# A change to a kernel

A Trainium2 kernel in Tile. Each change is traced through the code before it is run; then its result is given, and at the end why.

## The inputs

From the reference program:

~~~python
D_MODEL = 2048
BATCH = 1
SEQ = 256
DEPTH = 1
MLSTM_WIDTH = D_MODEL // 2
MLSTM_HEADS = 4
MLSTM_V_DIM = MLSTM_WIDTH // MLSTM_HEADS
MLSTM_QK_DIM = MLSTM_V_DIM // 2
MLSTM_CHUNK = 64
CONV_WIDTH = 4
S5_WIDTH = D_MODEL - MLSTM_WIDTH
S5_GROUP = 16
S5_GROUPS = S5_WIDTH // S5_GROUP
S5_STATE = 64
DT_MIN = 1e-3
DT_MAX = 1e-1
D_MIX = MLSTM_WIDTH + S5_WIDTH
QK_COLS = 2 * MLSTM_HEADS * MLSTM_QK_DIM
V_COLS = MLSTM_HEADS * MLSTM_V_DIM
O_COLS = MLSTM_WIDTH
GATE_COLS = MLSTM_HEADS
IN_COLS = QK_COLS + V_COLS + O_COLS + 2 * GATE_COLS + S5_WIDTH
D_FF = ((8 * D_MODEL // 3 + 255) // 256) * 256
EPS = 1e-6
kernel_name = "macaron_mlstm_s5_hybrid"
~~~

The reference program's inputs, by name, type and shape:

~~~text
x: float32 [1, 256, 2048]
ffn1_norm: float32 [1, 2048]
ffn1_w1: float32 [1, 2048, 5632]
ffn1_w3: float32 [1, 2048, 5632]
ffn1_w2: float32 [1, 5632, 2048]
mix_norm: float32 [1, 2048]
w_in: float32 [1, 2048, 4104]
conv_w: float32 [1, 4, 1024]
conv_b: float32 [1, 1024]
b_i: float32 [1, 4]
b_f: float32 [1, 4]
mlstm_norm: float32 [1, 1024]
lam_re: float32 [1, 64, 64]
lam_im: float32 [1, 64, 64]
log_dt: float32 [1, 64]
b_re: float32 [1, 64, 64, 16]
b_im: float32 [1, 64, 64, 16]
c_re: float32 [1, 64, 16, 64]
c_im: float32 [1, 64, 16, 64]
d_skip: float32 [1, 64, 16]
w_glu: float32 [1, 1024, 1024]
b_glu: float32 [1, 1024]
w_out: float32 [1, 2048, 2048]
ffn2_norm: float32 [1, 2048]
ffn2_w1: float32 [1, 2048, 5632]
ffn2_w3: float32 [1, 2048, 5632]
ffn2_w2: float32 [1, 5632, 2048]
final_norm: float32 [2048]
~~~

## The kernel

This version passes the check below. Parts that the changes do not touch are left out, as marked.

~~~python
from contextlib import ExitStack
import concourse.bass as bass
import concourse.tile as tile
from concourse import mybir
from concourse._compat import with_exitstack
from concourse.masks import make_identity
F32 = mybir.dt.float32
F32R = mybir.dt.float32r
AF = mybir.ActivationFunctionType
ALU = mybir.AluOpType
AX = mybir.AxisListType
PSUM = bass.MemoryType.PSUM
DRAM = bass.MemoryType.DRAM
P = 128
S = 256
TT = S // P
D = 2048
DFF = 5632
KD = D // P
NC = 512
KK = 2
FCH = DFF // NC
HALVES = (6, 5)
H = 4
DV = 256
L = 64
NCK = S // L
QK0, V0, O0, U0 = 0, 1024, 2048, 3080
GATE0 = 3072
GW = 36
NPAIR = 32
NJ = 8
HC = S // 2
EPS = 1e-6
S5_RATE = 0.69
AHEAD = 2
WIDE = 1088
WARM = 8
MORE_WARM = 4
MAGIC = 12582912.0
# ... lines 41 to 43 left out
TWO_PI = 6.283185307179586476925286766559
def _two_pi_parts():
    import math
    parts, rest = [], TWO_PI
    for bits in (8, 8, 8):
        e = math.floor(math.log2(abs(rest)))
        step = 2.0 ** (e - bits + 1)
        part = math.trunc(rest / step) * step
        parts.append(part)
        rest -= part
    parts.append(rest + 2.4492935982947064e-16)
    return parts
class _Layer:
    def __init__(self, ctx, tc, a, out):
        self.ctx, self.tc, self.nc, self.a, self.out = ctx, tc, tc.nc, a, out
        self.hooks = []
        self.bg = []
        self.rate = 1
        self.credit = 0
        self.steps = self.plan()
        self.ahead = []
    def pool(self, name, bufs=1, space=None, ctx=None):
        kw = {"space": space} if space is not None else {}
        if space is None:
            kw["reuse_waits"] = "tile"
        return (ctx or self.ctx).enter_context(self.tc.tile_pool(name=name, bufs=bufs, **kw))
    def after(self, steps, fn):
        self.hooks.append([steps, fn])
# ... lines 72 to 84 left out
    def drain_bg(self):
        while self.bg:
            self.bg.pop(0)()
    def bank(self):
        return self.tp.tile([P, 512], F32, name="tpb")
    def pair(self):
        return [self.acc.tile([P, 512], F32, name="accb") for _ in range(TT)]
    def plan(self):
        steps = []
        def add(name, ks, c0, n=NC):
            steps.extend((name, k, KK, c0, n) for k in ks[::KK])
        def ffn(l):
            c0 = 0
            for n in HALVES:
                for c in range(c0, c0 + n):
                    add(f"ffn{l}_w1", range(KD), c * NC)
                    add(f"ffn{l}_w3", range(KD), c * NC)
                for o in range(3 if l == 2 and c0 else 4):
                    add(f"ffn{l}_w2", range(4 * c0, 4 * (c0 + n)), o * NC)
                c0 += n
# ... lines 105 to 123 left out
    def weights(self, name, k, kk, c0, n):
        while self.steps and len(self.ahead) <= AHEAD:
            step = self.steps.pop(0)
            self.ahead.append((step, self.fetch(*step)))
        step, w = self.ahead.pop(0)
        assert step == (name, k, kk, c0, n), (step, name, k, kk, c0, n)
        return w
    def fetch(self, name, k, kk, c0, n):
        nc = self.nc
        view = self.wview(name)
        raw = self.wraw.tile([P, KK * NC], F32, name="wraw")[:, :kk * n]
        nc.sync.dma_start(out=raw.rearrange("p (k n) -> p k n", n=n), in_=view[:, k:k + kk, c0:c0 + n])
        hi = self.whi.tile([P, KK * NC], F32R, name="whi")[:, :kk * n]
        nc.scalar.copy(hi, raw)
        lo = self.wlo.tile([P, KK * NC], F32R, name="wlo")[:, :kk * n]
        nc.vector.tensor_sub(lo, raw, hi.bitcast(F32))
        return hi.rearrange("p (k n) -> p k n", n=n), lo.rearrange("p (k n) -> p k n", n=n)
    def step_tok(self, acc, xs, part, w, n, first, last):
# ... lines 142 to 144 left out
        for kk, (k, _) in enumerate(part):
# ... lines 146 to 152 left out
        for t, x, wt in todo:
# ... lines 154 to 156 left out
            seen.add(t)
    def gemm_tok(self, acc, xs, view, ks, c0, n, first=True, last=True):
        for i in range(0, len(ks), KK):
            part = ks[i:i + KK]
            w = self.weights(view, part[0][1], len(part), c0, n)
            self.step_tok(acc, xs, part, w, n, first and i == 0, last and i + KK >= len(ks))
            self.tick()
    def start(self, acc, view, gain):
        W = lambda i: self.weights(view, i * KK, KK, 0, NC)
        M = lambda i, w: self.step_tok(acc, self.xs, [(i * KK, 0), (i * KK + 1, 0)], w, NC, i == 0, i == 7)
        T = lambda c, halves=(0, 1): self.transpose_x(c, gain, halves)
        ET = mybir.EngineType
# ... lines 169 to 185 left out
    def gemm_ch(self, acc, xs, view, nk, c0):
        nc = self.nc
        for k0 in range(0, nk, KK):
# ... lines 189 to 198 left out
            for kk in range(KK):
                xh, xl = xs(k0 + kk)
                sp = k0 + kk == nk - 1
                for nt in range(4):
                    nc.tensor.matmul(o(nt), lhsT=wl[:, kk, ns(nt)], rhs=xh, start=False, stop=sp, **kw)
            self.tick()
    def wview(self, name):
        return self.a[name][0].rearrange("(k p) n -> p k n", p=P)
    def setup(self):
# ... lines 208 to 217 left out
        self.dram = self.ctx.enter_context(self.tc.tile_pool(name="s5dram", bufs=1, space=DRAM))
        self.acc = self.ctx.enter_context(self.tc.tile_pool(name="acc", bufs=4, space=PSUM))
        self.tp = self.ctx.enter_context(self.tc.tile_pool(name="tp", bufs=4, space=PSUM))
        c = self.const
        self.x = [self.xp.tile([P, TT, NC], F32, name=f"x{i}") for i in range(4)]
        xin = self.a["x"][0].rearrange("(t p) n -> p t n", p=P)
        vec0 = self.s5p.tile([KD, P], F32, name="vec0", tag="s5k0")
        nc.sync.dma_start(out=vec0, in_=self.a["ffn1_norm"][0].rearrange("(k p) -> k p", p=P))
        self.load_x = lambda i, a=0, b=NC: nc.sync.dma_start(out=self.x[i][:, :, a:b],
                                                             in_=xin[:, :, i * NC + a:i * NC + b])
        idle = self.junkp.tile([P, NC + 112], F32, name="junk")[:, :NC]
# ... lines 229 to 231 left out
        self.ident = c.tile([P, P], F32, name="ident")
        make_identity(nc, self.ident)
        self.ones = c.tile([P, P], F32, name="ones")
        nc.vector.memset(self.ones, 1.0)
        nc.scalar.activation(self.ones[:, 0:1], self.ones[:, 0:1], AF.Square)
        self.mhalf = c.tile([P, 72], F32, name="mhalf")[:, :8]
        nc.vector.memset(self.mhalf, -0.5)
        self.cols0 = c.tile([P, KD], F32, name="cols0")
        b = self.bank()
        nc.tensor.transpose(b[:, :KD], vec0, self.ident[:KD, :KD])
        nc.vector.tensor_copy(self.cols0, b[:, :KD])
        rows = 16 + 16 + 32 + 8 * 4
        vecs = self.s5p.tile([rows, P], F32, name="vecs", tag="s5k0")
# ... lines 245 to 258 left out
        self.cols = c.tile([P, rows], F32, name="cols")
        def late():
            b = self.bank()
            nc.tensor.transpose(b[:, :rows], vecs, self.ident[:rows, :rows])
            nc.vector.tensor_copy(self.cols, b[:, :rows])
            w = where["b_glu"]
            nc.vector.tensor_scalar(self.cols[:, w:w + 8], self.cols[:, w:w + 8], 0.5, None, op0=ALU.mult)
            w = where["mlstm_norm"]
            nc.vector.tensor_scalar(self.cols[:, w:w + 8], self.cols[:, w:w + 8], 0.5, None, op0=ALU.mult)
        self.after(6, late)
        self.col = lambda name, i: self.cols[:, where[name] + i:where[name] + i + 1]
        self.gcol = c.tile([GW, 1], F32, name="gcol")
# ... lines 271 to 273 left out
        self.wgr = c.tile([P, KD, 2 * H], F32, name="wgr")
    def warm(self, n):
        b = self.bank()
        for i in range(n):
            self.tc.keep_in_program_order(self.nc.tensor.matmul(
                b, lhsT=self.idle[:, :P], rhs=self.idle, start=True, stop=True))
    def new_xT(self):
        self.xh = [None] * 4
        self.xl = [None] * 4
        self.ss = self.small.tile([P, TT, 5], F32, name="ss")
    def square(self, dst, src):
        junk = self.junkp.tile([P, NC], F32, name="junk")[:, :src.shape[-1]]
        return self.nc.scalar.activation(junk, src, AF.Square, accum_out=dst)
    def sumsq(self, c):
        for t in range(TT):
            self.square(self.ss[:, t, c:c + 1], self.x[c][:, t, :])
    def transpose_x(self, c, gain, halves=(0, 1)):
        nc = self.nc
        if halves[0] == 0:
            self.xh[c] = self.xTp.tile([P, 4, S], F32R, name=f"xh{c}")
            self.xl[c] = self.xTp.tile([P, 4, S], F32R, name=f"xl{c}")
        xh, xl = self.xh[c], self.xl[c]
        for half in halves:
            b = self.bank()
            for i in range(2):
                kt = half * 2 + i
                for t in range(TT):
                    o = i * S + t * P
                    nc.tensor.transpose(b[:, o:o + P], self.x[c][:, t, kt * P:(kt + 1) * P], self.ident)
            for i in range(2):
                kt = half * 2 + i
                g = gain(c * 4 + kt)
                src = b[:, i * S:(i + 1) * S]
                nc.scalar.activation(xh[:, kt, :], src, AF.Copy, scale=g)
            for i in range(2):
                kt = half * 2 + i
# ... lines 310 to 313 left out
    def xs(self, k):
        return self.xh[k // 4][:, k % 4, :], self.xl[k // 4][:, k % 4, :]
    def finish_rstd(self):
        nc = self.nc
        tot = self.small.tile([P, TT], F32, name="tot")
        nc.vector.tensor_reduce(tot, self.ss[:, :, 0:4], op=ALU.add, axis=AX.X)
        ms = self.small.tile([P, TT], F32, name="ms")
        nc.vector.tensor_scalar(ms, tot, 1.0 / D, EPS, op0=ALU.mult, op1=ALU.add)
        rstd = self.small.tile([P, TT], F32, name="rstd")
        nc.gpsimd.tensor_tensor(rstd, ms, self.mhalf[:, :TT], op=ALU.pow)
        self.rstd = rstd
    def ffn(self, l, chunk_done):
        nc = self.nc
        w1, w3, w2 = (f"ffn{l}_{n}" for n in ("w1", "w3", "w2"))
        with ExitStack() as ctx:
            gp = self.pool(f"g{l}", HALVES[0], ctx=ctx)
# ... lines 330 to 332 left out
            for hi_, n in enumerate(HALVES):
                gs = []
                self.rate = self.ffn1_rate if l == 1 else 1
                for c in range(n):
# ... lines 337 to 339 left out
                    if l == 1 and cc == 0:
                        self.start(p1, w1, lambda k: self.cols0[:, k:k + 1])
                    else:
                        self.gemm_tok(p1, self.xs, w1, ks, cc * NC, NC)
                    s = []
                    for t in range(TT):
                        s.append(fp.tile([P, NC], F32, name=f"s{t}"))
                        nc.scalar.activation(s[t], p1[t], AF.Silu, scale=self.rstd[:, t:t + 1])
                    p3 = self.pair()
                    self.gemm_tok(p3, self.xs, w3, ks, cc * NC, NC)
# ... lines 350 to 352 left out
                    gh = gp.tile([P, 4, S], F32R, name="gh")
                    gl = gp.tile([P, 4, S], F32R, name="gl")
                    gs.append((gh, gl))
                    self.after(2, lambda s=s, gh=gh, gl=gl: self.split_T(s, gh, gl))
                for nc_ in range(4):
                    if l == 2 and hi_ == len(HALVES) - 1 and nc_ == 3:
                        self.tail(w2, gs, c0)
                        break
                    acc = self.pair()
                    ks = [(k, c0 * 4 + k) for k in range(4 * n)]
                    self.gemm_tok(acc, lambda k: (gs[k // 4][0][:, k % 4, :], gs[k // 4][1][:, k % 4, :]),
                                  w2, ks, nc_ * NC, NC)
                    for t in range(TT):
                        xt = self.x[nc_][:, t, :]
# ... lines 367 to 370 left out
    def tail(self, w2, gs, c0):
        nc = self.nc
        V = nc.vector
# ... lines 374 to 376 left out
        for half in range(2):
            col = c * NC + half * W
            ws = []
            for i, k0 in enumerate(range(0, n, 4)):
                raw = self.wraw.tile([P, KK * NC], F32, name="wraw")
                nc.sync.dma_start(out=raw.rearrange("p (k n) -> p k n", n=W),
                                  in_=self.wview(w2)[:, c0 * 4 + k0:c0 * 4 + k0 + 4, col:col + W])
                if half and i < 4:
                    hi = self.xTp.tile([P, 4, S], F32R, name=f"xh{i}").rearrange("p k n -> p (k n)")
                    lo = self.xTp.tile([P, 4, S], F32R, name=f"xl{i}").rearrange("p k n -> p (k n)")
                else:
                    hi = self.whi.tile([P, KK * NC], F32R, name="whi")
                    lo = self.wlo.tile([P, KK * NC], F32R, name="wlo")
                nc.scalar.copy(hi, raw)
                V.tensor_sub(lo, raw, hi.bitcast(F32))
                ws.append((hi.rearrange("p (k n) -> p k n", n=W), lo.rearrange("p (k n) -> p k n", n=W)))
                if not half:
                    if i == 0:
# ... lines 395 to 403 left out
        for t in range(TT):
# ... lines 405 to 409 left out
            tot = self.small.tile([P, 1], F32, name=f"ftot{t}")
            V.tensor_reduce(tot, self.ss[:, t, :], op=ALU.add, axis=AX.X)
            V.tensor_scalar(tot, tot, 1.0 / D, EPS, op0=ALU.mult, op1=ALU.add)
            r = self.small.tile([P, 1], F32, name=f"frstd{t}")
            nc.gpsimd.tensor_tensor(r, tot, self.mhalf[:, 0:1], op=ALU.pow)
            for i in (2, 0, 3, 1):
                xc = self.x[i][:, t, :]
                if i < 2:
                    nc.scalar.activation(xc, xc, AF.Copy, scale=r)
                elif i == 2:
                    V.tensor_scalar(xc, xc, r, None, op0=ALU.mult)
                else:
                    V.scalar_tensor_tensor(xt, xt, r, self.fn[:, D - W:], op0=ALU.mult, op1=ALU.mult)
                    V.tensor_scalar(x3[:, t, :W], x3[:, t, :W], r, None, op0=ALU.mult)
                nc.sync.dma_start(out=ov[:, t, i * NC:(i + 1) * NC], in_=xc)
    def tail_mm(self, acc, ts, gs, i, n, w):
        nc = self.nc
        wh, wl = w
        gh, gl = gs[i]
        for kk in range(4):
            st, sp = i == 0 and kk == 0, i * 4 + kk == n - 1
            for t in ts:
                o = acc[t][:, :NC // 2]
                tt = slice(t * P, (t + 1) * P)
                nc.tensor.matmul(o, lhsT=gh[:, kk, tt], rhs=wh[:, kk, :], start=st, stop=False)
                nc.tensor.matmul(o, lhsT=gh[:, kk, tt], rhs=wl[:, kk, :], start=False, stop=False)
                nc.tensor.matmul(o, lhsT=gl[:, kk, tt], rhs=wh[:, kk, :], start=False, stop=sp)
    def split_T(self, s, gh, gl):
        nc = self.nc
        for half in range(2):
            b = self.bank()
            for i in range(2):
                kt = half * 2 + i
                for t in range(TT):
                    o = i * S + t * P
                    nc.tensor.transpose(b[:, o:o + P], s[t][:, kt * P:(kt + 1) * P], self.ident)
            dh = gh[:, half * 2:half * 2 + 2, :].rearrange("p k s -> p (k s)")
            dl = gl[:, half * 2:half * 2 + 2, :].rearrange("p k s -> p (k s)")
            nc.scalar.copy(dh, b)
            nc.vector.tensor_sub(dl, b, dh.bitcast(F32))
    def ffn_ctx(self, l, ctx):
        if l == 1:
            self.s5_params(ctx)
        else:
            nc = self.nc
            fn = self.pool("fnp", ctx=ctx).tile([P, D], F32, name="fn")
            nc.scalar.dma_start(out=fn, in_=self.a["final_norm"].partition_broadcast(P))
            self.fn = fn
    def s5_params(self, ctx):
# ... lines 459 to 461 left out
        V, G = nc.vector, nc.gpsimd
        n = [0]
        def T(w=NPAIR, dt=F32):
            n[0] += 1
            return sp.tile([P, w], dt, name=f"sp{n[0]}")
        lamrow = sp.tile([NPAIR, 2, P], F32, name="lamrow")
        ldrow = sp.tile([1, 64], F32, name="ldrow")
        braw = [sp.tile([P, NPAIR, 16], F32, name=f"braw{i}") for i in range(2)]
        craw = [sp.tile([P, NJ, 64], F32, name=f"craw{i}") for i in range(2)]
        tasks = self.bg
        def load(**kw):
            tasks.append(lambda: nc.gpsimd.dma_start(**kw))
        tasks.extend([lambda: None] * 3)
        load(out=self.wgr, in_=self.wview("w_in")[:, :, GATE0:GATE0 + 2 * H])
# ... lines 476 to 486 left out
        maskh = sp.tile([P, 2], F32, name="maskh")
        maskg = sp.tile([P, 2], F32, name="maskg")
        maskq = sp.tile([P, 4], F32, name="maskq")
        def layout():
            b = self.bank()
            nc.tensor.transpose(b[:, 0:32], lamrow[:, 0, :], self.ident[:32, :32])
            nc.tensor.transpose(b[:, 32:64], lamrow[:, 1, :], self.ident[:32, :32])
            nc.tensor.matmul(b[:, 64:128], lhsT=self.ones[0:1, :], rhs=ldrow, start=True, stop=True)
            V.tensor_copy(lr, b[:, 0:32])
            V.tensor_copy(li, b[:, 32:64])
# ... lines 497 to 501 left out
            V.tensor_reduce(maskg, self.ident.rearrange("p (q g h) -> p g q h", q=4, g=2), op=ALU.add, axis=AX.XY)
        tasks.append(layout)
        def exp_parts(x, em1, s1, s2):
            xc, kf, k1, r, acc = T(), T(), T(), T(), T()
# ... lines 506 to 523 left out
        def f_dt():
            exp_parts(ld, em1, s1, s2)
            V.scalar_tensor_tensor(dt_, em1, 1.0, s1.bitcast(F32), op0=ALU.add, op1=ALU.mult)
            V.tensor_tensor(dt_, dt_, s2.bitcast(F32), op=ALU.mult)
        tasks.append(f_dt)
        s1b, s2b, em1b = T(dt=I32), T(dt=I32), T()
        def f_ea():
            V.tensor_tensor(ar, lr, dt_, op=ALU.mult)
            exp_parts(ar, em1b, s1b, s2b)
            V.tensor_tensor(sc, s1b.bitcast(F32), s2b.bitcast(F32), op=ALU.mult)
            V.scalar_tensor_tensor(ea, em1b, 1.0, s1b.bitcast(F32), op0=ALU.add, op1=ALU.mult)
            V.tensor_tensor(ea, ea, s2b.bitcast(F32), op=ALU.mult)
            V.tensor_tensor(eam1, em1b, sc, op=ALU.mult)
            V.scalar_tensor_tensor(eam1, sc, -1.0, eam1, op0=ALU.add, op1=ALU.add)
        tasks.append(f_ea)
        NA = 8 * NPAIR
        ang, nn, h2, sh, ch = T(NA), T(NA), T(NA), T(NA), T(NA)
        cosA, sinA, omc = T(NA), T(NA), T()
        av = ang.rearrange("p (m i) -> p m i", m=8)
        def f_ang():
            V.tensor_tensor(av[:, 0, :], li, dt_, op=ALU.mult)
            for m in range(1, 8):
                V.tensor_scalar(av[:, m, :], av[:, 0, :], float(2 ** m), None, op0=ALU.mult)
            V.tensor_scalar(nn, ang, INV2PI, MAGIC, op0=ALU.mult, op1=ALU.add)
            V.tensor_scalar(nn, nn, MAGIC, None, op0=ALU.subtract)
            for part in _two_pi_parts():
                V.scalar_tensor_tensor(ang, nn, -part, ang, op0=ALU.mult, op1=ALU.add)
            V.tensor_scalar(ang, ang, 0.5, None, op0=ALU.mult)
            V.tensor_tensor(h2, ang, ang, op=ALU.mult)
        tasks.append(f_ang)
        def f_sin():
            cs, f = [], 1.0
            for i in range(1, 7):
                f *= -(2 * i) * (2 * i + 1)
                cs.append(1.0 / f)
            cs = cs[::-1]
            V.tensor_scalar(sh, h2, cs[0], None, op0=ALU.mult)
            for cf in cs[1:]:
                V.scalar_tensor_tensor(sh, sh, cf, h2, op0=ALU.add, op1=ALU.mult)
            V.scalar_tensor_tensor(sh, sh, 1.0, ang, op0=ALU.add, op1=ALU.mult)
        tasks.append(f_sin)
        def f_cos():
            cs, f = [], 1.0
            for i in range(1, 8):
                f *= -(2 * i - 1) * (2 * i)
                cs.append(1.0 / f)
            cs = cs[::-1]
            V.tensor_scalar(ch, h2, cs[0], None, op0=ALU.mult)
# ... lines 572 to 577 left out
            V.tensor_copy(omc, nn[:, 0:NPAIR])
        tasks.append(f_cos)
        cv = cosA.rearrange("p (m i) -> p m i", m=8)
        sv = sinA.rearrange("p (m i) -> p m i", m=8)
        lbr, lbi, nr, fr, fi, t1, t2 = (T() for _ in range(7))
        self.R = self.const.tile([P, NPAIR], F32, name="R")
        def f_fac():
# ... lines 585 to 600 left out
            V.tensor_tensor(fi, t1, t0, op=ALU.mult)
        tasks.append(f_fac)
        bb = [[sp.tile([P, NPAIR, 16], F32, name=f"bb{ta}{ri}") for ri in range(2)] for ta in range(2)]
        tb = sp.tile([P, NPAIR, 16], F32, name="tb")
        def cmul(dst, x, yr, yi):
            yr_, yi_ = (y.unsqueeze(2).broadcast_to([P, NPAIR, 16]) for y in (yr, yi))
            V.tensor_tensor(dst[0], x[0], yr_, op=ALU.mult)
            V.tensor_tensor(tb, x[1], yi_, op=ALU.mult)
            V.tensor_tensor(dst[0], dst[0], tb, op=ALU.subtract)
            V.tensor_tensor(dst[1], x[0], yi_, op=ALU.mult)
            V.tensor_tensor(tb, x[1], yr_, op=ALU.mult)
            V.tensor_tensor(dst[1], dst[1], tb, op=ALU.add)
        tasks.append(lambda: cmul(bb[1], braw, fr, fi))
        tasks.append(lambda: cmul(bb[0], bb[1], lbr, lbi))
        self.spill = [[self.dram.tile([P, w], F32, name=f"spill{nm}{j}") for nm, w in
                       (("rot", 1024), ("w1", 512), ("w2", 512), ("k0", 128))] for j in range(NJ)]
        def per_j(j):
            ii = slice(4 * j, 4 * j + 4)
            rot, w1, w2, k0 = self.s5_tiles()
            rv = rot.rearrange("p (a q c) -> p a q c", a=2, q=4)
            tr = [st.tile([P, 4, 64], F32, name=f"tr{i}") for i in range(2)]
            def table(lo, hi):
                if lo == 0:
                    G.memset(rv[:, 0, :, 0:1], 1.0)
                    G.memset(rv[:, 1, :, 0:1], 0.0)
                for l in range(lo, hi):
                    k = 1 << l
                    pc, ps = (v[:, l + 1, ii].unsqueeze(2).broadcast_to([P, 4, k]) for v in (cv, sv))
                    for a, (u0, u1, op) in enumerate(((pc, ps, ALU.subtract), (ps, pc, ALU.add))):
                        G.tensor_tensor(tr[0][:, :, :k], rv[:, 0, :, 0:k], u0, op=ALU.mult)
                        G.tensor_tensor(tr[1][:, :, :k], rv[:, 1, :, 0:k], u1, op=ALU.mult)
                        G.tensor_tensor(rv[:, a, :, k:2 * k], tr[0][:, :, :k], tr[1][:, :, :k], op=op)
            stg = [st.tile([P, 4, 2, 2, 16], F32, name=f"stg{ri}") for ri in range(2)]
            def stage_b():
                mh = maskh.unsqueeze(1).unsqueeze(3).broadcast_to([P, 4, 2, 16])
                for ri in range(2):
                    for ta in range(2):
                        src = bb[ta][ri][:, ii, :].unsqueeze(2).broadcast_to([P, 4, 2, 16])
                        V.tensor_tensor(stg[ri][:, :, ta], src, mh, op=ALU.mult)
            stc = [st.tile([P, 2, 64], F32, name=f"stc{ri}") for ri in range(2)]
            def stage_c():
                for ri in range(2):
                    src = craw[ri][:, j, :].unsqueeze(1).broadcast_to([P, 2, 64])
                    self.tc.keep_in_program_order(V.tensor_tensor(
                        stc[ri], src, maskg.unsqueeze(2).broadcast_to([P, 2, 64]), op=ALU.mult))
            def trans():
                b = self.bank()
                for ri in range(2):
                    sv_ = stg[ri].rearrange("p (m d) t g h -> p m (d t g h)", d=2)
                    for m in range(2):
                        o = (ri * 2 + m) * P
                        nc.tensor.transpose(b[:, o:o + P], sv_[:, m, :], self.ident)
                nc.scalar.copy(w1, b)
                b2 = self.bank()
                for ri in range(2):
                    nc.tensor.transpose(b2[:, ri * P:(ri + 1) * P], stc[ri].rearrange("p g q -> p (g q)"), self.ident)
                nc.scalar.copy(w2[:, 0:128], b2[:, 0:128])
                nc.scalar.activation(w2[:, 128:256], b2[:, 128:256], AF.Copy, scale=-1.0)
            tw = [st.tile([P, 4, 32], F32, name=f"tw{i}") for i in range(2)]
            def clam():
                w = w2.rearrange("p (a q r) -> p a q r", a=4, q=4)
                lr_, li_ = (v[:, ii].unsqueeze(2).broadcast_to([P, 4, 32]) for v in (lbr, lbi))
                V.tensor_tensor(tw[0], w[:, 0], lr_, op=ALU.mult)
                V.tensor_tensor(tw[1], w[:, 1], li_, op=ALU.mult)
                V.tensor_tensor(w[:, 2], tw[0], tw[1], op=ALU.add)
                V.tensor_tensor(tw[0], w[:, 1], lr_, op=ALU.mult)
                V.tensor_tensor(tw[1], w[:, 0], li_, op=ALU.mult)
                V.tensor_tensor(w[:, 3], tw[0], tw[1], op=ALU.subtract)
            def kzero():
                b = self.bank()
                for q in range(4):
                    qs = slice(q * 32, (q + 1) * 32)
                    for ri in range(2):
                        nc.tensor.matmul(b[qs, 0:32], lhsT=stg[ri][:, q, 1].rearrange("p g h -> p (g h)"),
                                         rhs=w2[:, ri * P + q * 32:ri * P + (q + 1) * 32],
                                         start=(ri == 0), stop=(ri == 1), tile_position=(0, q * 32))
                V.tensor_tensor(k0.rearrange("p (q r) -> p q r", q=4),
                                b[:, 0:32].unsqueeze(1).broadcast_to([P, 4, 32]),
                                maskq.unsqueeze(2).broadcast_to([P, 4, 32]), op=ALU.mult)
            def spill():
                for t, d in zip((rot, w1, w2, k0), self.spill[j]):
                    nc.gpsimd.dma_start(out=d, in_=t)
            return [stage_b, stage_c, lambda: table(0, 4), trans, lambda: table(4, 6), clam, kzero,
                    lambda: table(6, 7), spill]
        for j in range(NJ):
            tasks.append(lambda j=j: tasks.__setitem__(slice(0, 0), per_j(j)))
        n_tasks, n_steps = len(tasks) + 9 * NJ, 2 * FCH * KD // KK + 4 * FCH * 4 // KK
        self.ffn1_rate = n_tasks / (n_steps - 8)
    def s5_tiles(self, skip=None):
        return [self.s5p.tile([P, w], F32, name=f"s5{nm}") if i != skip else None for i, (nm, w) in
                enumerate((("rot", 1024), ("w1", 512), ("w2", 512), ("k0", 128)))]
    def mixer(self, chunk_done):
        nc = self.nc
        V, G, A = nc.vector, nc.gpsimd, nc.scalar
        self.drain_bg()
        self.rate = 1
        with ExitStack() as ctx:
            ma = self.pool("mixa", ctx=ctx)
            mp = self.pool("mix", ctx=ctx)
            tp2 = self.pool("mix2", 2, ctx=ctx)
            win, wglu, wout = "w_in", "w_glu", "w_out"
            ks = [(k, k) for k in range(KD)]
            rstd = lambda t: self.rstd[:, t:t + 1]
            rB = mp.tile([P, S], F32, name="rB")
            hrstd = mp.tile([P, TT], F32, name="hrstd")
            def make_rB():
                b = self.bank()
                for t in range(TT):
                    dg = tp2.tile([P, S], F32, name="dg", tag="th")[:, :P]
                    V.tensor_scalar(dg, self.ident, rstd(t), None, op0=ALU.mult)
                    nc.tensor.matmul(b[:, t * P:(t + 1) * P], lhsT=self.ones, rhs=dg, start=True, stop=True)
                V.tensor_copy(rB, b[:, :S])
                V.tensor_scalar(hrstd, self.rstd, 0.5, None, op0=ALU.mult)
            self.after(7, make_rB)
            uT = [ma.tile([P, 4, 2, HC], F32, name=f"uT{i}", tag=f"uT{i}") for i in range(2)]
            u4 = [ma.tile([P, 8, HC], F32, name=f"u4{i}", tag=f"u4{i}") for i in range(2)]
            def evac_u(hf, acc):
                for b in range(2):
                    V.tensor_tensor(uT[hf][:, 2 * b:2 * b + 2].rearrange("p j t c -> p j c t"),
                                    acc[b].rearrange("p (j c t) -> p j c t", j=2, t=2),
                                    rB.rearrange("p (c t) -> p c t", t=2).unsqueeze(1).broadcast_to([P, 2, HC, 2]),
                                    op=ALU.mult)
                v4 = u4[hf].rearrange("p (j e) c -> p j e c", e=2)
                for q in range(4):
                    for ta in range(2):
                        r = (q % 2) * 64 + ta * 32
                        nc.gpsimd.dma_start(out=v4[r:r + 32, :, q // 2, :],
                                            in_=uT[hf][q * 32:(q + 1) * 32, :, ta, :])
            yT = ma.tile([P, NJ, S], F32, name="yT")
            yh = ma.tile([P, NJ, S], F32R, name="yh")
            yl = ma.tile([P, NJ, S], F32R, name="yl")
            Ss = [mp.tile([P, 4, HC + 1], F32, name=f"S{i}") for i in range(2)]
            for i in range(2):
                G.memset(Ss[i][:, :, 0:1], 0.0)
            Rt = [mp.tile([P, 4, HC], F32, name=f"Rt{i}") for i in range(2)]
            for i in range(2):
                G.memset(Rt[i][:, :, 0:1], 0.0)
            w1x = [mp.tile([P, 4, 2, P], F32, name=f"w1x{i}") for i in range(2)]
            for i in range(2):
                G.memset(w1x[i], 0.0)
            def s5(j):
                hf, jj = j // 4, j % 4
                env = {}
                def load():
                    rot, _, w2, k0 = self.s5_tiles(1)
                    for t, d in zip((rot, w2, k0), (self.spill[j][0],) + tuple(self.spill[j][2:])):
                        nc.sync.dma_start(out=t, in_=d)
                    w1 = w1x[j % 2]
                    for d in range(2):
                        nc.sync.dma_start(out=w1[d * 64:(d + 1) * 64, :, d, :], in_=self.spill[j][1]
                                          [d * 64:(d + 1) * 64, :].rearrange("p (r c) -> p r c", c=P))
                    rv = rot.rearrange("p (a q c) -> p a q c", a=2, q=4)
                    At = [mp.tile([P, 4, HC], F32, name=f"A{i}") for i in range(4)]
                    self.tc.keep_in_program_order(A.copy(
                        Rt[j % 2][:, :, 1:], self.R[:, 4 * j:4 * j + 4].unsqueeze(2).broadcast_to([P, 4, HC - 1])))
                    env["t"] = rv, w1, w2, k0, At
                def drive():
                    rv, w1, w2, k0, At = env["t"]
                    X = []
                    for ri in range(2):
                        b = self.bank()
                        for q in range(4):
                            nc.tensor.matmul(b[:, q * P:(q + 1) * P], lhsT=w1[:, ri * 2 + q // 2, q % 2, :],
                                             rhs=u4[hf][:, 2 * jj + q // 2, :], start=True, stop=True)
                        X.append(b.rearrange("p (q c) -> p q c", q=4))
                    cs, sn = rv[:, 0], rv[:, 1]
                    V.tensor_tensor(At[0], X[0], cs, op=ALU.mult)
                    V.tensor_tensor(At[3], X[0], sn, op=ALU.mult)
                    V.tensor_tensor(At[1], X[1], sn, op=ALU.mult)
                    V.tensor_tensor(At[2], X[1], cs, op=ALU.mult)
                    G.tensor_tensor(At[0], At[0], At[1], op=ALU.add)
                    G.tensor_tensor(At[2], At[2], At[3], op=ALU.subtract)
                def scan():
                    rv, w1, w2, k0, At = env["t"]
                    for a in (0, 2):
                        x = At[a].rearrange("p q c -> p (q c)")
                        V.tensor_tensor_scan(x, Rt[j % 2].rearrange("p q c -> p (q c)"), x, 0.0,
                                             op0=ALU.mult, op1=ALU.add)
                def unrotate():
                    rv, w1, w2, k0, At = env["t"]
                    cs, sn = rv[:, 0], rv[:, 1]
                    zr, zi, Bt = At[0], At[2], (At[1], At[3])
                    G.tensor_tensor(Bt[0], zr, cs, op=ALU.mult)
                    G.tensor_tensor(Bt[1], zi, sn, op=ALU.mult)
                    G.tensor_tensor(Ss[0][:, :, 1:], Bt[0], Bt[1], op=ALU.subtract)
                    G.tensor_tensor(Bt[0], zi, cs, op=ALU.mult)
                    G.tensor_tensor(Bt[1], zr, sn, op=ALU.mult)
                    G.tensor_tensor(Ss[1][:, :, 1:], Bt[0], Bt[1], op=ALU.add)
                def emit():
                    rv, w1, w2, k0, At = env["t"]
                    b = self.bank()
                    kw = dict(skip_group_check=True)
                    nc.tensor.matmul(b[:, 0:HC], lhsT=k0, rhs=uT[hf][:, jj, 0, :], start=True, stop=False, **kw)
                    for ta in range(2):
                        for ri in range(2):
                            for q in range(4):
                                qs = slice(q * 32, (q + 1) * 32)
                                o = ((1 - ta) * 2 + ri) * P + q * 32
                                nc.tensor.matmul(b[qs, ta * HC:(ta + 1) * HC], lhsT=w2[:, o:o + 32],
                                                 rhs=Ss[ri][:, q, ta:ta + HC], start=False, stop=(ri == 1),
                                                 tile_position=(0, q * 32), **kw)
                    V.scalar_tensor_tensor(yT[:, j, :], uT[hf][:, jj].rearrange("p t c -> p (t c)"),
                                           self.col("d_skip", j), b[:, :S], op0=ALU.mult, op1=ALU.add)
                def act():
                    A.activation(yT[:, j, :], yT[:, j, :], AF.Gelu_apprx_tanh)
                    A.copy(yh[:, j, :], yT[:, j, :])
                    V.tensor_sub(yl[:, j, :], yT[:, j, :], yh[:, j, :].bitcast(F32))
                return [load, drive, scan, unrotate, emit, act]
            s5_parts = [s5(j) for j in range(NJ)]
            for j in range(NJ + 1):
                now = s5_parts[j] if j < NJ else []
                old = s5_parts[j - 1] if j else []
                self.bg.extend(now[:3] + old[4:5] + now[3:4] + old[5:])
            def u_chunk(hf):
                acc = self.pair()
                self.gemm_ch(acc, self.xs, win, KD, U0 + hf * NC)
                evac_u(hf, acc)
            self.rate = 0
            u_chunk(0)
            wg = mp.tile([P, 2, KD, GW], F32R, name="wg", tag="qkc")
            G.memset(wg.bitcast(F32), 0.0)
            for g in range(2):
                A.copy(wg[:, 0, :, 32 * g:32 * g + H], self.wgr[:, :, g * H:(g + 1) * H])
            for g in range(2):
                V.tensor_sub(wg[:, 1, :, 32 * g:32 * g + H], self.wgr[:, :, g * H:(g + 1) * H],
                             wg[:, 0, :, 32 * g:32 * g + H].bitcast(F32))
            gbank = self.bank()
            for k in range(KD):
                xh, xl = self.xs(k)
                for i, (w, x) in enumerate(((0, xh), (0, xl), (1, xh))):
                    nc.tensor.matmul(gbank[0:GW, 0:S], lhsT=wg[:, w, k, :], rhs=x, start=(k == 0 and i == 0),
                                     stop=(k == KD - 1 and i == 2))
            Dm = mp.tile([P, H, 384], F32, name="Dm")
            em = mp.tile([P, TT, H], F32, name="em")
            for i, part in zip((1, 8, 12), self.gates(ma, mp, gbank, rB, Dm, em)):
                self.after(i, part)
            self.rate = S5_RATE
            u_chunk(1)
            oth = mp.tile([P, TT, 1024], F32, name="oth")
            for c in range(2):
                acc = self.pair()
                self.gemm_tok(acc, self.xs, win, ks, O0 + c * NC, NC)
                for t in range(TT):
                    dst = oth[:, t, c * NC:(c + 1) * NC]
                    A.activation(dst, acc[t], AF.Tanh, scale=hrstd[:, t:t + 1])
                    G.tensor_scalar(dst, dst, 1.0, None, op0=ALU.add)
            qkc = mp.tile([P, 8, S], F32, name="qkc", tag="qkc")
            qkp = [None] * 2
            def conv(hf, i):
                j = hf * 4 + i
                src = qkp[hf][:, i, :]
                o = qkc[:, j, :]
                V.tensor_scalar(o, src[:, 3:3 + S], self.col("conv_w", 24 + j), self.col("conv_b", j),
                                op0=ALU.mult, op1=ALU.add)
                for w in range(3):
                    V.scalar_tensor_tensor(o, src[:, w:w + S], self.col("conv_w", w * 8 + j), o,
                                           op0=ALU.mult, op1=ALU.add)
                A.activation(o, o, AF.Silu)
            def scores(h):
                b = self.bank()
                q, k = qkc[:, h, :], qkc[:, 4 + h, :]
                nc.tensor.matmul(b[:, 0:S], lhsT=k[:, 0:P], rhs=q, start=True, stop=True)
                nc.tensor.matmul(b[:, S:S + P], lhsT=k[:, P:S], rhs=q[:, P:S], start=True, stop=True)
                V.scalar_tensor_tensor(Dm[:, h, :], b[:, :384], float(P) ** -0.5, Dm[:, h, :],
                                       op0=ALU.mult, op1=ALU.mult)
            for hf in range(2):
                acc = self.pair()
                self.gemm_ch(acc, self.xs, win, KD, QK0 + hf * NC)
                qkp[hf] = ma.tile([P, WIDE], F32, name=f"qkp{hf}", tag=f"qkp{hf}")[:, :4 * (S + 3)].rearrange("p (j s) -> p j s", j=4)
                G.memset(qkp[hf][:, :, 0:3], 0.0)
                for b in range(2):
                    V.tensor_tensor(qkp[hf][:, 2 * b:2 * b + 2, 3:], acc[b].rearrange("p (j s) -> p j s", j=2),
                                    rB.unsqueeze(1).broadcast_to([P, 2, S]), op=ALU.mult)
                for i in range(4):
                    self.after(1 + 2 * i, lambda hf=hf, i=i: conv(hf, i))
            vx = []
            hm, hmh, hml = [None], [None] * 2, [None] * 2
            def heads(c):
                banks = [[self.bank() for t in range(TT)] for h in range(2)]
                ss = tp2.tile([P, TT, 2], F32, name="hss")
                den = tp2.tile([P, TT, 2], F32, name="den")
                for h in range(2):
                    hh = 2 * c + h
                    for t in range(TT):
                        o = banks[h][t][:, :DV + 1]
                        nc.tensor.matmul(o, lhsT=Dm[:, hh, t * P:(t + 1) * P], rhs=vx[c][:, 0, h, :],
                                         start=True, stop=(t == 0))
                        if t == 1:
                            nc.tensor.matmul(o, lhsT=Dm[:, hh, S:S + P], rhs=vx[c][:, 1, h, :],
                                             start=False, stop=True)
                        junk = self.junkp.tile([P, NC], F32, name="junk")
                        A.activation(junk[:, :DV], o[:, :DV], AF.Square, accum_out=ss[:, t, h:h + 1])
                        V.tensor_copy(den[:, t, h:h + 1], o[:, DV:])
                V.scalar_tensor_tensor(den, den, -1.0, den, op0=ALU.mult, op1=ALU.max)
                V.tensor_tensor(den, den, em[:, :, 2 * c:2 * c + 2], op=ALU.max)
                V.reciprocal(den, den)
                V.tensor_tensor(ss, ss, den, op=ALU.mult)
                V.tensor_tensor(ss, ss, den, op=ALU.mult)
                V.tensor_scalar(ss, ss, 1.0 / DV, EPS, op0=ALU.mult, op1=ALU.add)
                G.tensor_tensor(ss, ss, self.mhalf[:, 0:4].rearrange("p (t h) -> p t h", t=2), op=ALU.pow)
                V.tensor_tensor(den, den, ss, op=ALU.mult)
                hm[0] = oth.rearrange("p t (h d) -> p t h d", h=H)
                for h in range(2):
                    hh = 2 * c + h
                    for t in range(TT):
                        V.scalar_tensor_tensor(hm[0][:, t, hh, :], banks[h][t][:, :DV], den[:, t, h:h + 1],
                                               oth[:, t, hh * DV:(hh + 1) * DV], op0=ALU.mult, op1=ALU.mult)
            def heads_T(c):
                hmh[c] = ma.tile([P, 4, S], F32R, name=f"hmh{c}", tag=f"qkp{c}")
                hml[c] = ma.tile([P, 4, S], F32R, name=f"hml{c}", tag=f"vx{c}")
                for half in range(2):
                    b = self.bank()
                    hh = 2 * c + half
                    for i in range(2):
                        for t in range(TT):
                            o = i * S + t * P
                            nc.tensor.transpose(b[:, o:o + P], hm[0][:, t, hh, i * P:(i + 1) * P], self.ident)
                    for i in range(2):
                        kt = half * 2 + i
                        g = self.col("mlstm_norm", c * 4 + kt)
                        src = b[:, i * S:(i + 1) * S]
                        A.activation(hmh[c][:, kt, :], src, AF.Copy, scale=g)
                        V.scalar_tensor_tensor(hml[c][:, kt, :], src, g, hmh[c][:, kt, :].bitcast(F32),
                                               op0=ALU.mult, op1=ALU.subtract)
            for c in range(2):
                v = ma.tile([P, WIDE], F32, name=f"vx{c}", tag=f"vx{c}")[:, :4 * (DV + 1)].rearrange("p (t h d) -> p t h d", t=TT, h=2)
                G.memset(v[:, :, :, DV:], 1.0)
                vx.append(v)
                acc = self.pair()
                self.gemm_tok(acc, self.xs, win, ks, V0 + c * NC, NC)
                for t in range(TT):
                    A.activation(v[:, t, :, 0:DV], acc[t].rearrange("p (h d) -> p h d", h=2), AF.Copy, scale=rstd(t))
                if c == 0:
                    for h, n in enumerate((1, 2, 5, 6)):
# ... lines 935 to 941 left out
            def add_x(c, acc):
                for t in range(TT):
                    xt = self.x[c][:, t, :]
                    V.tensor_tensor(xt, acc[t], xt, op=ALU.add)
# ... lines 946 to 958 left out
            hsh = [ma.tile([P, 4, S], F32R, name=f"hsh{i}", tag=f"uT{i}") for i in range(2)]
            hsl = [ma.tile([P, 4, S], F32R, name=f"hsl{i}", tag=f"u4{i}") for i in range(2)]
            def evac_glu(hf, acc):
                for i in range(4):
                    j = hf * 4 + i
                    th = tp2.tile([P, S], F32, name="th")
                    A.activation(th, acc[i // 2][:, (i % 2) * S:(i % 2 + 1) * S], AF.Tanh, scale=0.5,
                                 bias=self.col("b_glu", j))
                    hs = tp2.tile([P, S], F32, name="hs")
                    V.scalar_tensor_tensor(hs.rearrange("p (c t) -> p t c", t=2),
                                           th.rearrange("p (t c) -> p t c", t=2), 1.0,
                                           yT[:, j, :].rearrange("p (t c) -> p t c", t=2), op0=ALU.add, op1=ALU.mult)
                    A.activation(hsh[hf][:, i, :], hs, AF.Copy, scale=0.5)
                    V.scalar_tensor_tensor(hsl[hf][:, i, :], hs, 0.5, hsh[hf][:, i, :].bitcast(F32),
                                           op0=ALU.mult, op1=ALU.subtract)
            for hf in range(2):
                acc = self.pair()
                self.gemm_ch(acc, lambda k: (yh[:, k, :], yl[:, k, :]), wglu, NJ, hf * NC)
                evac_glu(hf, acc)
            sx = lambda k: (hsh[k // 4][:, k % 4, :], hsl[k // 4][:, k % 4, :])
            for c in range(4):
# ... lines 980 to 983 left out
    def gates(self, ma, mp, gbank, rB, Dm, em):
        nc = self.nc
        V, G, A = nc.vector, nc.gpsimd, nc.scalar
        raw = ma.tile([GW, 4, S], F32, name="g_rows", tag="vx1")
        rows = raw[0:H]
        more = ma.tile([H, 4, S], F32, name="g_more", tag="qkp1")
        E = ma.tile([H, NCK, S], F32, name="g_E", tag="vx0")
# ... lines 991 to 995 left out
        zero = mp.tile([H, L], F32, name="g_zero")
        mp_ = mp.tile([H, NCK + 1], F32, name="g_mp")
        ec = mp.tile([P, 8, H], F32, name="g_ec")
        def rows_part():
# ... lines 1000 to 1005 left out
            A.activation(e, f, AF.Abs)
            A.activation(e, e, AF.Exp, scale=-1.0)
            A.activation(e, e, AF.Ln, bias=self.ones[0:H, 0:1])
            V.scalar_tensor_tensor(f, f, 0.0, e, op0=ALU.min, op1=ALU.subtract)
# ... lines 1010 to 1012 left out
            for c in range(NCK):
                s = slice(c * L, (c + 1) * L)
                e1 = slice(c * L + L - 1, c * L + L)
                V.tensor_tensor_scan(M[:, s], zero, E0[:, s], mp_[:, c:c + 1], op0=ALU.add, op1=ALU.max)
                V.tensor_tensor(mp_[:, c + 1:c + 2], M[:, e1], bc[:, e1], op=ALU.add)
# ... lines 1018 to 1025 left out
        def columns_part():
            b = self.bank()
            src = [E[:, c, 0:P] for c in range(NCK)] + [E[:, c, P:S] for c in (2, 3)] + [mr[:, 0:P], mr[:, P:S]]
            for i, s in enumerate(src):
                nc.tensor.transpose(b[:, i * H:(i + 1) * H], s, self.ident[0:H, 0:H])
            V.tensor_copy(ec, b[:, 0:8 * H].rearrange("p (i h) -> p i h", h=H))
            A.activation(em, ec[:, 6:8, :], AF.Exp, scale=-1.0)
        def matrix_part():
            for h2 in range(2):
                b = self.bank()
                for hh in range(2):
                    nc.tensor.matmul(b[:, hh * S:(hh + 1) * S], lhsT=oneh[:, h2 * 2 + hh, :], rhs=M,
                                     start=True, stop=True)
                for hh in range(2):
                    h = h2 * 2 + hh
                    mb = b[:, hh * S:(hh + 1) * S]
                    for o, c0, n in ((0, 0, NCK), (S, NCK, NCK // 2)):
                        t0 = S - n * L
# ... lines 1044 to 1057 left out
        def then(gain):
            def done(c):
                if c == 0:
                    self.new_xT()
                self.sumsq(c)
                if c == 3:
                    self.finish_rstd()
                    self.after(2, lambda: self.transpose_x(c, gain))
                else:
                    self.after(1, lambda: self.transpose_x(c, gain))
            return done
# ... lines 1069 to 1071 left out
        def done(c):
            if c == 0:
                self.new_xT()
            self.sumsq(c)
            for t in range(TT):
                nc.gpsimd.tensor_tensor(self.x[c][:, t, :], self.x[c][:, t, :], self.fn[:, c * NC:(c + 1) * NC],
                                        op=ALU.mult)
        self.ffn(2, done)
@with_exitstack
def layer_kernel(ctx: ExitStack, tc: tile.TileContext, a: dict, out: bass.AP):
    ET = mybir.EngineType
    with tc.manual_schedule(engines={ET.SP}):
        _Layer(ctx, tc, a, out).run()
_INS = ["x", "ffn1_norm", "ffn1_w1", "ffn1_w3", "ffn1_w2", "mix_norm", "w_in", "conv_w", "conv_b", "b_i", "b_f",
        "mlstm_norm", "lam_re", "lam_im", "log_dt", "b_re", "b_im", "c_re", "c_im", "d_skip", "w_glu", "b_glu",
        "w_out", "ffn2_norm", "ffn2_w1", "ffn2_w3", "ffn2_w2", "final_norm"]
_OUT = (1, S, D)
def kernel(**inputs):
# ... lines 1090 to 1096 left out
    for name in _INS:
        v = _np.ascontiguousarray(inputs[name])
        arrays[f"in_{name}_dram"] = v
        args[name] = nc.dram_tensor(f"in_{name}_dram", v.shape, _mybir.dt.from_np(v.dtype), kind="ExternalInput").ap()
    out = nc.dram_tensor("out_0_dram", _OUT, F32, kind="ExternalOutput").ap()
# ... lines 1102 to 1106 left out
~~~

## The check

Each version is built for the chip and then run in the instruction-level simulator with its race detector on. The run must end, and the outputs must be finite and agree with the reference within bounds. A version can fail by a data race, a semaphore race, a deadlock, NaN or inf, wrong values, a read of memory that it has not written, or a refusal by the build. The simulator fills memory that was never written with NaN and refuses most reads of bytes that still belong to an earlier tile. Tile gives a tile its slot at its first write; tiles of one tag take their slots in the order in which the code first writes them, while other ready work may be reordered; a deadlock over slots is found when the kernel is built.

## Change 1, to the kernel above

~~~diff
--- before.py
+++ after.py
@@ -735,20 +735,13 @@
             Rt = [mp.tile([P, 4, HC], F32, name=f"Rt{i}") for i in range(2)]
             for i in range(2):
                 G.memset(Rt[i][:, :, 0:1], 0.0)
-            w1x = [mp.tile([P, 4, 2, P], F32, name=f"w1x{i}") for i in range(2)]
-            for i in range(2):
-                G.memset(w1x[i], 0.0)
             def s5(j):
                 hf, jj = j // 4, j % 4
                 env = {}
                 def load():
-                    rot, _, w2, k0 = self.s5_tiles(1)
-                    for t, d in zip((rot, w2, k0), (self.spill[j][0],) + tuple(self.spill[j][2:])):
+                    rot, w1, w2, k0 = self.s5_tiles()
+                    for t, d in zip((rot, w1, w2, k0), self.spill[j]):
                         nc.sync.dma_start(out=t, in_=d)
-                    w1 = w1x[j % 2]
-                    for d in range(2):
-                        nc.sync.dma_start(out=w1[d * 64:(d + 1) * 64, :, d, :], in_=self.spill[j][1]
-                                          [d * 64:(d + 1) * 64, :].rearrange("p (r c) -> p r c", c=P))
                     rv = rot.rearrange("p (a q c) -> p a q c", a=2, q=4)
                     At = [mp.tile([P, 4, HC], F32, name=f"A{i}") for i in range(4)]
                     self.tc.keep_in_program_order(A.copy(
@@ -756,13 +749,16 @@
                     env["t"] = rv, w1, w2, k0, At
                 def drive():
                     rv, w1, w2, k0, At = env["t"]
-                    X = []
-                    for ri in range(2):
-                        b = self.bank()
-                        for q in range(4):
-                            nc.tensor.matmul(b[:, q * P:(q + 1) * P], lhsT=w1[:, ri * 2 + q // 2, q % 2, :],
-                                             rhs=u4[hf][:, 2 * jj + q // 2, :], start=True, stop=True)
-                        X.append(b.rearrange("p (q c) -> p q c", q=4))
+                    bs = [self.bank(), self.bank()]
+                    for q2 in range(2):
+                        for e in range(2):
+                            for d in range(2):
+                                ri, q, ds = d ^ e, 2 * q2 + d, slice(d * 64, (d + 1) * 64)
+                                o = (ri * 2 + q2) * P
+                                nc.tensor.matmul(bs[ri][:, q * P:(q + 1) * P], lhsT=w1[ds, o:o + P],
+                                                 rhs=u4[hf][ds, 2 * jj + q2, :], start=True, stop=True,
+                                                 tile_position=(d * 64, 0))
+                    X = [b.rearrange("p (q c) -> p q c", q=4) for b in bs]
                     cs, sn = rv[:, 0], rv[:, 1]
                     V.tensor_tensor(At[0], X[0], cs, op=ALU.mult)
                     V.tensor_tensor(At[3], X[0], sn, op=ALU.mult)
~~~

### Trace

1. The diff, hunk by hunk.
- Hunk 1a removes the two `w1x` tiles ([P, 4, 2, P], pool `mp`) and their `G.memset(w1x[i], 0.0)`.
- Hunk 1b: `load` calls `self.s5_tiles()` with no skip, so it allocates `s5w1` ([P, 512], pool `s5p`) and loads it with one DMA from `self.spill[j][1]`. The two half-partition DMAs into `w1x[j % 2]` go.
- Hunk 2: `drive` takes two banks of tag `tpb` up front and issues eight 64-row matmuls with `tile_position=(d * 64, 0)`. It reads `w1[ds, o:o + P]` and `u4[hf][ds, 2 * jj + q2, :]`.

2. Who writes the new `w1` before it is read? In `per_j`, `nc.scalar.copy(w1, b)` fills all 128 × 512 values, and `spill` stores the whole tile to `self.spill[j][1]`. `load` zips four tiles with the four entries of `self.spill[j]` in the order rot, w1, w2, k0, with widths 1024, 512, 512, 128 on both sides. The passing code already read this DRAM tile in two halves, so the dependency on the store is of the same kind. Every byte that `drive` reads comes from this DMA.

3. Slots and space. Tag `s5w1` is already used in `s5p` by `per_j`, so the pool does not grow. `mp` shrinks by 2 × 4 × 2 × 128 × 4 = 8192 bytes per partition. The creation of `s5p` is in left-out lines of `setup`, so its `bufs` is not visible; the worst case is one slot. The queue `now[:3] + old[4:5] + now[3:4] + old[5:]` gives load(j), drive(j), scan(j), emit(j−1), unrotate(j), act(j−1). The only reader of `w1` for j is drive(j), which is traced before load(j+1).

4. Can the SP queue, held in order by `manual_schedule`, block on this slot? The `w1` DMA of load(j+1) waits for the matmuls of drive(j). Those need `w1`(j), issued earlier on SP, `u4` from GpSimd DMAs, and two banks. None of these sits behind load(j+1) on SP. The old double buffer waited on drive(j−1); the new wait is on drive(j), whose VectorE consumers already gate the `rot` DMA when there is one slot. For j = 0 the wait is on the last `spill` DMA, which is traced before load(0). No cycle forms through `s5w1`.

5. Arithmetic, old form. `w1x[:, r, d, :]` held columns r·128..(r+1)·128 of the spilled `w1` on partitions d·64..(d+1)·64 and zero elsewhere. The old matmul used r = ri·2 + q//2 and d = q % 2, contracting over 128 partitions of `u4[hf][:, 2jj + q//2, :]`. Only half d contributed. `evac_u` writes rows r = 0, 32, 64, 96 for both values of q//2, so `u4` is fully written and finite.

6. Arithmetic, new form. q = 2·q2 + d gives q//2 = q2 and q % 2 = d, and o = (ri·2 + q2)·128 is the same column block. The trips:
- q2=0, e=0: d=0 → ri 0, q 0, o 0, bank 0 columns 0:128; d=1 → ri 1, q 1, o 256, bank 1 columns 128:256.
- q2=0, e=1: d=0 → ri 1, q 0, o 256, bank 1 columns 0:128; d=1 → ri 0, q 1, o 0, bank 0 columns 128:256.
- q2=1, e=0: d=0 → ri 0, q 2, o 128, bank 0 columns 256:384; d=1 → ri 1, q 3, o 384, bank 1 columns 384:512.
- q2=1, e=1: d=0 → ri 1, q 2, o 384, bank 1 columns 256:384; d=1 → ri 0, q 3, o 128, bank 0 columns 384:512.

All eight (ri, q) pairs occur once, and both banks are covered in full. The largest `u4` index is 2·3 + 1 = 7 of 8, and o + P peaks at 512. The values equal the old ones.

7. Operand legality. `lhsT` is [64, 128] and `rhs` is [64, 128], both F32 in SBUF, both starting at partition d·64. The output is [128, 128] starting at partition 0. The Trainium skill, "TensorE: Matmul & The Clock Gate", requires the row position to match the operands' start partition and the column position to match the output's, at 0/32/64/96. Positions (0, 0) and (64, 0) fit.

8. Written-bits. Every matmul has `start=True, stop=True`. A start clears bits over the bank but leaves data, and nothing accumulates afterwards. Blocks written earlier stay readable by the four `V.tensor_tensor` reads. Two banks live together is also what the old `X` list held.

9. Neighbours on TensorE: do two row tiles write one bank at once? The issue sequence as (row tile, bank) is m1 (0, b0), m2 (64, b1), m3 (0, b1), m4 (64, b0), m5 (0, b0), m6 (64, b1), m7 (0, b1), m8 (64, b0). The `d ^ e` term separates the pair within one e: m1 and m2 go to different banks. Across the e boundary it does not. m2 and m3 are adjacent, come from rows 64 and 0, and both write `bs[1]`. The same holds for m4 and m5 on `bs[0]`, and for m6 and m7 on `bs[1]`. Each output spans all 128 partitions, so all four quadrants are shared.

10. Does anything keep m3 from overlapping m2? The Trainium skill, "TensorE: Matmul & The Clock Gate", states that matmuls start and end in program order, but that those on distinct row groups run concurrently, starting a few nanoseconds apart. m3 shares its rows with m1, so it follows m1; that holds it back only until m1 clears its tile, while m2 started after m1 and can still be writing. The Trainium skill, "PSUM — Partial Sum Buffer", states that different row tiles may not access one bank at the same time, that software has to synchronise them, and that disjoint columns of the same bank × quadrant still collide.

11. Is there a wait in the code? Tile gives two TensorE instructions queue order only, and same-bank writes from different row tiles are the case this does not cover. m2 and m3 write disjoint columns of one tile and have no data dependency. `drive` adds no manual dependency and no reader between them. A different scheduling order does not remove the fault: each bank receives two writes from row tile 0 and two from row tile 64 with no semaphore among them. The old code used full 128-row matmuls, so the exposure is new.

12. Removed waits. The memsets ordered only accesses to `w1x`, its DMAs and the matmuls that read it, which are gone too. Nothing else named `w1x`, and the `Ss` and `Rt` memsets remain.

13. Weighing. Shapes, indices, coverage, slots and values all close. One fault stays open: unsynchronised writes from row tiles 0 and 64 into the same PSUM tile, first m2 and m3 on `bs[1]` in drive(0). It is present on every schedule and comes before any value is read from these banks. The forecast is a PSUM bank conflict reported as a data race. A refusal at build time, or a detector that accepts queue order for this pair, are the less likely alternatives.

Verdict before the run: it fails with a data race (chance of passing: 27 in 100).

### Result

The version failed with a data race.

~~~text
PsumBankConflict: PSUM bank conflict (core 0): PE WRITE(tpb_6908) and the earlier PE WRITE(tpb_6908) both use PSUM bank 5, partitions 0-31, and nothing orders them: the earlier instruction is PE instruction #3777 and engine PE is only synchronized with PE instructions through #3655. PSUM collision: two Tensor Engine matmuls from different row tiles (stationary operands at SBUF partitions 64 and 0, tiling mode 64x128) write the same PSUM bank quadrant (partitions 0-127 and 0-127) without ordering. The PE array runs different row tiles of one tiling mode concurrently; on trn2 this is NRT error 1004 (PSUM_COLLISION) at 4 or more fp32 columns per matmul and silently wrong sums at 1-2 columns.
Prior Instruction I-6910 :  PE Matmult wait:S[DMASW1_49]>=128 out=[dt.float32@tpb_6908_set+128:[[512, 128], [1, 128]]] in=[dt.float32@u40_6415_set+65536:[[1024, 64], [1, 128]], dt.float32@s5w1_6865_set+33024:[[512, 64], [1, 128]]] start_tensor_calc=True stop_tensor_calc=True tile_size=(64, 128) tile_position=(64, 0) 
Current Instruction I-6911 :  PE Matmult out=[dt.float32@tpb_6908_set:[[512, 128], [1, 128]]] in=[dt.float32@u40_6415_set:[[1024, 64], [1, 128]], dt.float32@s5w1_6865_set+256:[[512, 64], [1, 128]]] start_tensor_calc=True stop_tensor_calc=True tile_size=(64, 128) tile_position=(0, 0) 
~~~

## Trying a fix

Step 9 found it: instruction I-6910, position (64, 0), columns 128:256, is m2; I-6911, position (0, 0), columns 0:128, is m3. Both write tpb_6908, which is `bs[1]`, bank 5. The repair tried here gives each row tile its own bank.

~~~diff
--- before.py
+++ after.py
@@ -754,15 +754,15 @@
                         for e in range(2):
                             for d in range(2):
-                                ri, q, ds = d ^ e, 2 * q2 + d, slice(d * 64, (d + 1) * 64)
+                                ri, ds = d ^ e, slice(d * 64, (d + 1) * 64)
                                 o = (ri * 2 + q2) * P
-                                nc.tensor.matmul(bs[ri][:, q * P:(q + 1) * P], lhsT=w1[ds, o:o + P],
+                                nc.tensor.matmul(bs[d][:, o:o + P], lhsT=w1[ds, o:o + P],
                                                  rhs=u4[hf][ds, 2 * jj + q2, :], start=True, stop=True,
                                                  tile_position=(d * 64, 0))
-                    X = [b.rearrange("p (q c) -> p q c", q=4) for b in bs]
+                    X = [b.rearrange("p (r q c) -> p r q c", r=2, q=2) for b in bs]
                     cs, sn = rv[:, 0], rv[:, 1]
-                    V.tensor_tensor(At[0], X[0], cs, op=ALU.mult)
-                    V.tensor_tensor(At[3], X[0], sn, op=ALU.mult)
-                    V.tensor_tensor(At[1], X[1], sn, op=ALU.mult)
-                    V.tensor_tensor(At[2], X[1], cs, op=ALU.mult)
+                    for d in range(2):
+                        for i, ri, tab in ((0, 0, cs), (3, 0, sn), (1, 1, sn), (2, 1, cs)):
+                            V.tensor_tensor(At[i].rearrange("p (q d) c -> p d q c", d=2)[:, d], X[d][:, ri],
+                                            tab.rearrange("p (q d) c -> p d q c", d=2)[:, d], op=ALU.mult)
                     G.tensor_tensor(At[0], At[0], At[1], op=ALU.add)
                     G.tensor_tensor(At[2], At[2], At[3], op=ALU.subtract)
~~~

`bs[0]` now takes only row tile 0 and `bs[1]` only row tile 64, four disjoint blocks each, so no bank mixes row tiles. The bank count stays at two. Eight VectorE products cover q = 2·q2 + d for every `At` tile, each with one PSUM input. The new risk is a wrong interleave or an access pattern the build refuses; the index count closes, so passing is likely. Chance of passing: 87 in 100.

The patched version passed the check.

The pass confirms that one bank per row tile removes the unordered writes, and that the regrouped blocks reach the right `At` columns within the bounds; the patched version was not run on a chip. It cures the fault and keeps the 64-row matmuls, the single `w1` load and two banks. A bank per row tile was not the only repair open: a wait between the writes of different row tiles would also have ordered them. It gives up the four whole-tile VectorE products for eight half-size ones. No other printed place needs the mend.

## Why change 1 failed

The deciding rule is the PSUM rule that step 10 cites: two TensorE writes from different row tiles of one tiling mode into one bank × quadrant need software ordering, even on disjoint columns. Queue order is not enough. Before the change, `drive` used full 128-row matmuls, so no second row tile existed. These matmuls write 128 columns each, so a chip would be harmed too (not run).

The trace in hindsight. Step 9 decided it, with steps 10 and 11 supplying the rule and the missing wait. The first result settled both doubts of step 13: the build accepted the kernel, and the detector does not accept queue order across row tiles. Steps 3 and 4 rested on the left-out `bufs` of `s5p` and took one slot as the worst case; the builds found no slot deadlock. The race ended the first run before step 6 could be tested. The patched version passed with the same blocks regrouped by d, which bears out that step's operand indices and products, though not its bank and column layout.

To carry over. When a change splits matmuls into row tiles, as `tile_position=(d * 64, 0)` does here, list the issue order as (row tile, bank) across loop boundaries as well as inside the innermost loop. Two different row tiles of one tiling mode writing one bank × quadrant need a wait or an explicit drain between them, or separate PSUM tiles, even on disjoint columns.
